# A change to a kernel

A Trainium2 kernel in raw Bass. Each change is traced through the code before it is run; then its result is given, and at the end why.

## The inputs

From the reference program:

~~~python
D_MODEL = 1024
BATCH = 1
SEQ = 512
DEPTH = 2
GRID_W = 64
CTX_LEN = 256
HEAD_DIM = 64
D_MIX = D_MODEL
W_SC = D_MIX // 4
W_CF = D_MIX // 4
W_GA = D_MIX // 4
W_WA = D_MIX - W_SC - W_CF - W_GA
N_HEADS_GA = W_GA // HEAD_DIM
N_KV_GA = N_HEADS_GA // 2
N_HEADS_WA = W_WA // HEAD_DIM
N_KV_WA = N_HEADS_WA // 2
SC_WIDTH = 3
CF_WIDTH = 31
WINDOW = 128
BLOCK = 128
ROPE_THETA = 10000.0
N_GROUPS = 4
N_PER_GROUP = 8
N_EXPERTS = N_GROUPS * N_PER_GROUP
TOP_K = 2
D_EXPERT = D_MODEL // 2
MOE_BLOCK = 128
NORM_EPS = 1e-6
NEG = -1e30
PROJ_SIZES = (W_SC, W_SC, W_SC, 2 * W_CF,
              W_GA, N_KV_GA * HEAD_DIM, N_KV_GA * HEAD_DIM,
              W_WA, N_KV_WA * HEAD_DIM, N_KV_WA * HEAD_DIM)
D_IN = sum(PROJ_SIZES)
kernel_name = 'hybrid_head_group_flow_block'
_drawn_inputs = setup_inputs
def setup_inputs(seed: int = 0) -> dict:
    key = jax.random.key(seed)
    ks = iter(jax.random.split(key, 27))
    L, D = DEPTH, D_MODEL
    def nrm(shape, scale):
        return jax.random.normal(next(ks), shape, jnp.float32) * scale
    def gain(shape):
        return 1.0 + nrm(shape, 0.05)
    return {
        'x': nrm((BATCH, SEQ, D), 1.0),
        'c': nrm((BATCH, D), 1.0),
        'ctx': nrm((BATCH, CTX_LEN, D), 1.0),
        'c_ctx': nrm((D,), 1.0),
        'mod_w': nrm((L, D, 6 * D), 0.5 * D ** -0.5),
        'mod_b': nrm((L, 6 * D), 0.02),
        'norm1_g': gain((L, D)),
        'norm2_g': gain((L, D)),
        'w_in': nrm((L, D, D_IN), D ** -0.5),
        'conv_a_w': nrm((L, SC_WIDTH, W_SC), SC_WIDTH ** -0.5),
        'conv_b_w': nrm((L, CF_WIDTH, W_CF), CF_WIDTH ** -0.5),
        'conv_b_b': nrm((L, W_CF), 0.02),
        'ln_b_g': gain((L, W_CF)),
        'ln_b_b': nrm((L, W_CF), 0.02),
        'qn_c_g': gain((L, HEAD_DIM)),
        'kn_c_g': gain((L, HEAD_DIM)),
        'qn_d_g': gain((L, HEAD_DIM)),
        'kn_d_g': gain((L, HEAD_DIM)),
        'sink_d': nrm((L, N_HEADS_WA), 0.5),
        'w_out': nrm((L, D_MIX, D), D_MIX ** -0.5),
        'rg_w': nrm((L, D, N_GROUPS), D ** -0.5),
        'rg_b': nrm((L, N_GROUPS), 0.01),
        're_w': nrm((L, D, N_EXPERTS), D ** -0.5),
        're_b': nrm((L, N_EXPERTS), 0.01),
        'e_gate': nrm((L, N_EXPERTS, D, D_EXPERT), D ** -0.5),
        'e_up': nrm((L, N_EXPERTS, D, D_EXPERT), D ** -0.5),
        'e_down': nrm((L, N_EXPERTS, D_EXPERT, D), D_EXPERT ** -0.5),
    }
def setup_inputs(seed=0):
    import zlib
    import numpy as np
    out = dict(_drawn_inputs(seed))
    spreads = {}
    factors = {'ctx': 2.824,
     'conv_b_b': 7.803,
     'ln_b_g': 5.269,
     'ln_b_b': 8.0,
     'qn_c_g': 8.0,
     'kn_c_g': 8.0,
     'qn_d_g': 8.0,
     'kn_d_g': 8.0,
     'sink_d': 8.0,
     'rg_b': 52.759,
     're_b': 6.211}
    for name, (base, spread) in spreads.items():
        noise = np.random.default_rng([zlib.crc32(name.encode()), seed]).standard_normal(out[name].shape)
        drawn = base * np.exp(spread * noise) if base else spread * noise
        out[name] = __import__('jax').numpy.asarray(drawn.astype(out[name].dtype))
    for name, factor in factors.items():
        out[name] = (out[name] * factor).astype(out[name].dtype)
    return out
~~~

## The kernel

This version passes the check below. Parts that the changes do not touch are left out, as marked.

~~~python
from contextlib import ExitStack
import concourse.bass as bass
from concourse import mybir
F32 = mybir.dt.float32
I32 = mybir.dt.int32
U32 = mybir.dt.uint32
ACT = mybir.ActivationFunctionType
ALU = mybir.AluOpType
AX = mybir.AxisListType
P = 128
D = 1024
KD = D // P
S = 512
C = 256
DEPTH = 2
XT, CT = S // P, C // P
NT = XT + CT
TOK = S + C
HD = 64
SCALE = HD ** -0.5
W_SC, W_CF, TAPS_A, TAPS_B = 256, 256, 3, 31
NG, NPG = 4, 8
NE = NG * NPG
DE = 512
B = 64
# ... lines 26 to 51 left out
def steps_before_attention(layer):
# ... lines 53 to 56 left out
    mod = [("mod", n) for n in range(12 * DEPTH)]
    steps, mod = mod[:MOD_FIRST], mod[MOD_FIRST:]
    for n, step in enumerate(conv + qkv):
        beside = 2 if n == 9 else 0 if n in (14, 15, 21) else 1
        steps += [step, *mod[:beside]]
        mod = mod[beside:]
    return steps
MOD_FIRST = 4
# ... lines 65 to 76 left out
        if chunk_of(layer, step) not in chunks:
# ... lines 78 to 82 left out
def hybrid_flow_block(nc, x, ctx_tokens, conditions, consts, smalls, rows, w_mod, w_in, w_out, w_router,
                      e_gate, e_up, e_down, out):
    stack = ExitStack()
    with stack:
# ... lines 87 to 90 left out
        def sems(name):
            return [sem(f"{name}{layer}") for layer in range(DEPTH)]
        h2_dram = [nc.dram_tensor(f"h2_dram{l}", ((TOK, S)[l] * 2, D // 2), F32, kind="Internal").ap() for l in range(DEPTH)]
        y_dram = [nc.dram_tensor(f"y_dram{l}", ((2 * (TOK, S)[l] + B) * 2, D // 2), F32, kind="Internal").ap() for l in range(DEPTH)]
        ring = sb("ring", [P, SLOTS, SLOT])
        xres = sb("xres", [P, NT, D])
        r1 = sb("r1", [P, 6144])
        r2 = sb("r2", [P, 6144])
        r3 = sb("r3", [P, 6144])
        const = sb("const", [P, N_CONST])
        small = sb("small", [P, DEPTH, N_SMALL])
        row = sb("row", [P, DEPTH, N_ROW])
        cond = sb("cond", [P, KD, 32])
        mod_row = sb("mod_row", [P, 512])
        mod = sb("mod", [P, DEPTH, 6 * KD, 2])
        amp = sb("amp", [P, 2, KD])
        ssq = sb("ssq", [P, NT])
        rstd = sb("rstd", [P, NT])
        qk_sum = sb("qk_sum", [P, 8])
        qk_std = sb("qk_std", [P, 8])
        qk_rstd = sb("qk_rstd", [P, 8])
        inverse = mod_row[:, 0:2 * P].rearrange("p (b n) -> p b n", b=2)
        inv_rows = mod_row[:, 2 * P:3 * P]
# ... lines 114 to 120 stand in the diff
        h2T = r1[:, 0:2048].rearrange("p (b k t) -> p b k t", b=2, k=KD)
        h2_tok = r1[:, 2048:4096].rearrange("p (b n) -> p b n", b=2)
        scratch = r1[:, 4096:5120].rearrange("p (b n) -> p b n", b=2)
        catT = r2[:, :].rearrange("p (k t) -> p k t", k=8)
        glu_w = 15 + S + 15 + C + 15
        glu = r2[:, 3072:3072 + 2 * glu_w].rearrange("p (i t) -> p i t", i=2)
        square = r2[:, 3072:3072 + 1536].rearrange("p (i t) -> p i t", i=2)
        qk = r2[:, 4704:5088]
        qk_tmp = r2[:, 5088:5472]
        ln_std = r2[:, 3072:3072 + TOK]
        xg = r2[:, 0:512]
        xgT = r2[:, 1024:1536].rearrange("p (j h t) -> p j h t", j=4, h=2)
        silu = r2[:, 1536:1792]
        hid = r2[:, 1792:2048]
        hidT = r2[:, 2048:2304].rearrange("p (j h t) -> p j h t", j=2, h=2)
        y_rows = r2[:, 2560:3072]
        xn = r3[:, :].rearrange("p (i n) -> p i n", i=NT)
        v_tok = r3[:, 0:1536].rearrange("p (i n) -> p i n", i=NT)
        qT = r3[:, 1536:4608].rearrange("p (i t) -> p i t", i=4)
        kT = r3[:, 4608:6144].rearrange("p (i t) -> p i t", i=2)
        cx_w = 1 + S + 1 + C + 1
        cx = r3[:, 1536:1536 + 2 * cx_w].rearrange("p (i t) -> p i t", i=2)
        conv_a = r3[:, 4608:6144].rearrange("p (i t) -> p i t", i=2)
# ... lines 144 to 152 stand in the diff
                n *= d
            v = r3[:, first:first + n]
            if len(dims) == 2:
                v = v.rearrange("p (a b) -> p a b", a=dims[0])
            if len(dims) == 3:
                v = v.rearrange("p (a b c) -> p a b c", a=dims[0], b=dims[1])
            return v
# ... lines 160 to 165 left out
        ident, ones = cst("ident"), cst("ones")
# ... lines 167 to 172 left out
        ps = stack.enter_context(nc.psum_tensor("ps", [P, 8, 512], F32))
        ps_flat = ps[:, :, :].rearrange("p b n -> p (b n)")
        consts_in = sem("consts_in")
        x_in = sem("x_in")
        first_half, second_half = sem("first_half"), sem("second_half")
        vec = sem("vector_step")
        act_step = sem("scalar_step")
        cond_ready = sem("cond_ready")
        mod_psum = sems("mod_psum")
# ... lines 182 to 188 stand in the diff
        qk_scaled, qk_ready, qkT_psum, qkT_ready = sems("qk_scaled"), sems("qk_ready"), sems("qkT_psum"), sems("qkT_ready")
        conv_done, ln_psum, ln_centred, ln_sq = sems("conv_done"), sems("ln_psum"), sems("ln_centred"), sems("ln_sq")
        ln_stds, ln_done = sems("ln_stds"), sems("ln_done")
        s_psum, neg_max, exp_done, sink_exp = sems("s_psum"), sems("neg_max"), sems("exp_done"), sems("sink_exp")
        pT_psum, pT_ready, o_psum, o_ready = sems("pT_psum"), sems("pT_ready"), sems("o_psum"), sems("o_ready")
        keys_zeroed, keys_padded = sems("keys_zeroed"), sems("keys_padded")
        inv_ready = sems("inv_ready")
        amp_ready, bc_psum, bc_ready = sems("amp_ready"), sems("bc_psum"), sems("bc_ready")
        out_psum, out_read, x_mid = sems("out_psum"), sems("out_read"), sems("x_mid")
        h2_ready, h2_stored = sems("h2_ready"), sems("h2_stored")
        h2T_psum, h2T_ready, logit_psum = sems("h2T_psum"), sems("h2T_ready"), sems("logit_psum")
        router_in = sem("router_in")
        route_exp, route_ask = sems("route_exp"), sems("route_ask")
        chosen, rank_psum, onehots, list_psum, route_done = (sems("chosen"), sems("rank_psum"), sems("onehots"),
                                                             sems("list_psum"), sems("route_done"))
        idx_copied, gathered, scattered = sems("idx_copied"), sems("gathered"), sems("scattered")
        gate_psum, up_psum, silu_ready, hid_ready = sems("gate_psum"), sems("up_psum"), sems("silu_ready"), sems("hid_ready")
        xgT_psum, xgT_ready, hidT_psum, hidT_ready = sems("xgT_psum"), sems("xgT_ready"), sems("hidT_psum"), sems("hidT_ready")
        y_psum, y_ready = sems("y_psum"), sems("y_ready")
        y_loaded = [sem(f"y_loaded_tile{i}_") for i in range(NT)]
        y_scaled, y_weighted, x_done = sems("y_scaled"), sems("y_weighted"), sems("x_done")
        out_stored = sem("out_stored")
        def tiles_of(layer):
            return NT if layer == 0 else XT
        def streams_of(layer):
            return [(0, 0, S), (1, S, C)][:2 if layer == 0 else 1]
        def key_tiles(layer, group, i):
            if i >= XT:
# ... lines 217 to 239 left out
        def turned_bank(n):
            return 7 if n < MOD_CONV else 1
        def slot_ap(n, width=512):
            return ring[:, n % SLOTS, 0:8 * width].rearrange("p (k n) -> p k n", k=8)
# ... lines 244 to 323 left out
        def _(pe):
# ... lines 325 to 327 left out
            def mod_sums(n):
                wait_chunk(chunk_index(0, ("mod", n)))
                if n >= 2:
                    pe.wait_ge(mod_rows, n - 1 if n <= MOD_CONV else n)
                w = slot_ap(chunk_index(0, ("mod", n)))
                for k in range(2):
                    for g in range(4):
                        mm = pe.matmul(ps[32 * g:32 * g + 32, mod_bank(n), :], cond[:, 2 * g + k, :], w[:, 2 * g + k, :],
                                       start=(k == 0), stop=(k == 1), tile_position=(0, 32 * g))
                mm.then_inc(mod_psum[n // 12], 1)
            def mod_turn(n):
                pe.wait_ge(mod_rows, n + 1)
                for t in range(4):
                    at = 8 * n + 2 * t
                    mm = pe.matmul(ps[:, turned_bank(n), at:at + 2], mod_row[:, t * P:(t + 1) * P], cst("select"),
# ... lines 343 to 364 stand in the diff
                    pe.wait_ge(conv_act[layer], at - 1)
                w = slot_ap(n, width)
                col = ct * P - first
# ... lines 368 to 374 stand in the diff
                pe.wait_ge(qk_ready[layer], u + 1)
                if u >= 2:
                    pe.wait_ge(qkT_ready[layer], u - 1)
                elif layer == 0:
                    pe.wait_ge(mod_rows, MOD_CONV)
                    pe.wait_ge(mod_ready, 3)
                for r in range(2 if is_full(layer, i) else 0):
                    pe.transpose(ps[:, 6 + u % 2, r * P:(r + 1) * P], qk[:, r * P:(r + 1) * P], ident)
                pe.transpose(ps[:, 6 + u % 2, 2 * P:3 * P], qk[:, 256:384], ident).then_inc(qkT_psum[layer], 1)
            def qkv_projection(layer, u):
                i = u % NT
                n = chunk_index(layer, ("qkv", u))
                if i == 0:
                    wait_chunk(n)
                if u >= 2:
                    pe.wait_ge(qk_scaled[layer], u - 1)
                elif layer == 0 and u == 1:
# ... lines 392 to 398 stand in the diff
                    qk_transposes(layer, u - 1)
            def ln_sums(layer, which):
                if which == 0:
                    pe.wait_ge(conv_done[layer], 2 * len(streams_of(layer)))
                    src = catT[:, 2:4, :]
                else:
                    pe.wait_ge(ln_sq[layer], 2)
                    src = square
                for j, t0, tn in streams_of(layer):
                    for i in range(2):
                        mm = pe.matmul(ps[:, 2 + j, 0:tn], ones, src[:, i, t0:t0 + tn], start=(i == 0), stop=(i == 1))
                mm.then_inc(ln_psum[layer], 1)
            def scores(layer, u, unit):
# ... lines 412 to 420 left out
                if w:
# ... lines 422 to 424 left out
                    if group == 1 and i < XT - 1:
# ... lines 426 to 429 left out
                pe.matmul(ps[:, bank + 1, 0:C], q, kT_pad[:, group, kv, S:TOK], start=True, stop=True).then_inc(s_psum[layer], 1)
            def attend(layer, u, unit, last_pT):
                i, group, kv, r = unit
                a, b = key_tiles(layer, group, i)
                tiles = list(range(a, b)) + list(range(XT, NT))
# ... lines 435 to 438 left out
                for n in range(len(tiles)):
                    at = 512 - w + n * P
                    mm = pe.transpose(ps_flat[:, 2048 + at:2048 + at + P], prob[:, u % 2, at:at + P], ident)
                mm.then_inc(pT_psum[layer], 1)
            def weigh(layer, pair, unit):
                i, group, kv, _ = unit
                a, b = key_tiles(layer, group, i)
                tiles = list(range(a, b)) + list(range(XT, NT))
# ... lines 447 to 450 left out
                for n, t in enumerate(tiles):
                    at = 512 - w + n * P
                    for r in range(2):
                        mm = pe.matmul(ps[r * HD:(r + 1) * HD, 6 + pair % 2, 0:P],
# ... lines 455 to 458 left out
                pe.transpose(ps[:, 6 + pair % 2, P:2 * P], inverse[:, pair % 2, :], ident).then_inc(o_psum[layer], 1)
# ... lines 460 to 477 left out
            def broadcast(layer, b):
                _, column, _, j = bc_list(layer)[b]
                if column is None:
                    pe.wait_ge(amp_ready[layer], 4)
                if b >= 2:
                    pe.wait_ge(bc_ready[layer], b - 1)
                for k in range(KD):
                    value = amp[:, j, k:k + 1] if column is None else mod[:, layer, column + k, j:j + 1]
                    mm = pe.transpose(ps_flat[:, bc_bank(b) * 512 + k * P:bc_bank(b) * 512 + (k + 1) * P],
                                      value.to_broadcast([P, P]), ident)
                mm.then_inc(bc_psum[layer], 1)
            def h2_transposes(layer, i):
# ... lines 490 to 492 left out
                for k in range(KD):
                    mm = pe.transpose(ps_flat[:, 2048 + k * P:2048 + (k + 1) * P], h2_tok[:, i % 2, k * P:(k + 1) * P], ident)
                mm.then_inc(h2T_psum[layer], 1)
            def logits(layer, i):
# ... lines 497 to 499 left out
                for k in range(KD):
                    mm = pe.matmul(ps[:, 6, i * 36:(i + 1) * 36], h2T[:, i % 2, k, :], router_w[:, k, :],
                                   start=(k == 0), stop=(k == KD - 1))
                mm.then_inc(logit_psum[layer], 1)
            def out_projection(layer):
# ... lines 505 to 510 left out
                for u in range(2 * tiles):
# ... lines 512 to 522 left out
                    mm.then_inc(out_psum[layer], 1)
# ... lines 524 to 535 left out
            def ranks(layer):
# ... lines 537 to 539 left out
                pe.matmul(ps[:, 0, 0:tiles * NE], cst("before"), picked[:, 0:tiles, :], start=True, stop=False)
# ... lines 541 to 544 left out
                mm.then_inc(rank_psum[layer], 1)
            def lists(layer):
# ... lines 547 to 551 left out
                mm.then_inc(list_psum[layer], 1)
            def experts(layer):
                def in_transposes():
                    for j in range(4):
                        mm = pe.transpose(ps[:, 4, j * P:(j + 1) * P], xg[:, j * P:(j + 1) * P], ident)
                    mm.then_inc(xgT_psum[layer], 1)
                def side_by_side(bank, width, x, w, k, last):
                    for g in range(2):
                        mm = pe.matmul(ps[g * B:(g + 1) * B, bank, 0:width], x, w[:, k, g * width:(g + 1) * width],
# ... lines 561 to 564 left out
                with pe.Fori(0, NE // 2) as pair:
                    for odd in range(2):
# ... lines 567 to 570 left out
                        with pe.Fori(first, end) as q:
                            pe.wait_ge(xgT_ready[layer], q + 1)
                            pe.wait_ge(first_half, loaded(n) + PAIR * pair)
                            for k in range(KD):
                                if k == KD // 2:
                                    pe.wait_ge(second_half, loaded(n) + PAIR * pair)
                                mm = side_by_side(0, DE // 2, xgT[:, k % 4, k // 4, :], gate, k, KD - 1)
                            mm.then_inc(gate_psum[layer], 1)
                            pe.wait_ge(first_half, loaded(n + 1) + PAIR * pair)
                            for k in range(KD):
                                if k == KD // 2:
                                    pe.wait_ge(second_half, loaded(n + 1) + PAIR * pair)
                                mm = side_by_side(1, DE // 2, xgT[:, k % 4, k // 4, :], up, k, KD - 1)
                            mm.then_inc(up_psum[layer], 1)
# ... lines 585 to 587 left out
                            for j in range(2):
                                mm = pe.transpose(ps[:, 2, j * P:(j + 1) * P], hid[:, j * P:(j + 1) * P], ident)
                            mm.then_inc(hidT_psum[layer], 1)
# ... lines 591 to 593 left out
                            for k in range(4):
                                if k == 2:
                                    pe.wait_ge(second_half, loaded(n + 2) + PAIR * pair)
                                mm = side_by_side(3, D // 2, hidT[:, k % 2, k // 2, :], down, k, 3)
                            mm.then_inc(y_psum[layer], 1)
            pe.wait_ge(consts_in, 80)
            pe.wait_ge(cond_ready, 1)
            for layer in range(DEPTH):
# ... lines 602 to 625 left out
                if layer == 0:
                    pe.wait_ge(mod_ready, 4)
# ... lines 628 to 638 left out
        def _(ve):
            steps = [0]
            def own(ins):
                steps[0] += 1
                ins.then_inc(vec, 1)
            def settle(back=0):
                ve.wait_ge(vec, steps[0] - back)
            def amplitude(layer, name, column, before):
                for j in range(2):
                    ins = nc.vector.scalar_tensor_tensor(out=amp[:, j, :], in0=mod[:, layer, column:column + KD, j],
                                                         scalar=1.0, in1=sml(layer, name), op0=ALU.add, op1=ALU.mult)
                    ins.then_inc(amp_ready[layer], 1)
                ve.wait_ge(amp_ready[layer], before + 2)
            def mod_copy(layer, first, end, n, turned):
                ve.wait_ge(mod_turned, turned)
                bias = sml(layer, "mod_b")[:, 4 * first:4 * end].unsqueeze(2).to_broadcast([P, 4 * (end - first), 2])
                at = 8 * (12 * layer + first)
# ... lines 656 to 673 stand in the diff
                        ins = nc.vector.memset(pads[0][:, :, at:at + pads[2]], 0.0)
                ins.then_inc(pads_ready[layer], 1)
                ve.wait_ge(pads_ready[layer], 1)
            def conv_a_group(layer):
                w = sml(layer, "conv_a")
                for i in range(2):
                    ve.wait_ge(conv_act[layer], CONV_ACT[2 + i])
                    ve.wait_ge(conv_psum[layer], CONV_AT[4 + i] + 1)
                    for j, t0, tn in streams_of(layer):
                        at = t0 + 1 + j
                        ins = nc.vector.tensor_tensor(cx[:, i, at:at + tn], cx[:, i, at:at + tn],
                                                      ps[:, (i % 2) * 2 + j, 0:tn], ALU.mult)
                    ins.then_inc(conv_mul[layer], 1)
                for i in range(2):
                    ve.wait_ge(conv_mul[layer], i + 1)
                    for tap in range(TAPS_A):
                        for j, t0, tn in streams_of(layer):
                            src = cx[:, i, t0 + j + tap:t0 + j + tap + tn]
                            dst = conv_a[:, i, t0:t0 + tn]
                            wt = w[:, i * TAPS_A + tap:i * TAPS_A + tap + 1]
                            if tap == 0:
                                own(nc.vector.tensor_scalar(dst, src, wt, None, ALU.mult))
                            else:
                                own(nc.vector.scalar_tensor_tensor(out=dst, in0=src, scalar=wt, in1=dst,
                                                                   op0=ALU.mult, op1=ALU.add))
                        settle()
                    for j, t0, tn in streams_of(layer):
                        own(nc.vector.tensor_tensor(catT[:, i, t0:t0 + tn], catT[:, i, t0:t0 + tn],
                                                    conv_a[:, i, t0:t0 + tn], ALU.mult))
            def glu_product(layer):
                for i in range(2):
                    ve.wait_ge(conv_act[layer], CONV_ACT[8 + i])
                    for j, t0, tn in streams_of(layer):
                        at = t0 + 15 * (1 + j)
# ... lines 708 to 710 left out
            def conv_b_tap(layer, tap):
                w = sml(layer, "conv_b")
                ns = len(streams_of(layer))
                for i in range(2):
                    if tap:
                        settle(0 if tap == TAPS_B - 1 else ns)
                    for j, t0, tn in streams_of(layer):
# ... lines 718 to 724 left out
                        ins = nc.vector.scalar_tensor_tensor(out=dst, in0=src, scalar=wt, in1=dst,
                                                             op0=ALU.mult, op1=ALU.add)
                        if tap == TAPS_B - 1:
                            ins.then_inc(conv_done[layer], 1)
                        else:
                            own(ins)
            def rotate(layer, u):
                group, i = divmod(u, NT)
                full = is_full(layer, i)
                c0 = 0 if full else 256
# ... lines 735 to 738 left out
                nc.vector.tensor_reduce(qk_sum[:, h0:6], qk_tmp[:, c0:384].rearrange("p (h d) -> p h d", d=HD),
                                        AX.X, ALU.add).then_inc(qk_sums[layer], 1)
# ... lines 741 to 752 left out
                nc.vector.tensor_tensor(heads[:, nh - 2:nh, :], bank[:, nh - 2:nh, :],
                                        qk_rstd[:, 4:6].unsqueeze(2).to_broadcast([P, 2, HD]),
                                        ALU.mult).then_inc(qk_scaled[layer], 1)
# ... lines 756 to 760 left out
                ins = nc.vector.tensor_tensor(heads[:, nh - 2:nh, :], heads[:, nh - 2:nh, :],
                                              gains[:, HD:2 * HD].unsqueeze(1).to_broadcast([P, 2, HD]), ALU.mult)
                if i >= XT:
                    ins.then_inc(qk_ready[layer], 1)
# ... lines 765 to 778 left out
                nc.vector.tensor_tensor(qk[:, :], qk[:, :], qk_tmp[:, :], ALU.add).then_inc(qk_ready[layer], 1)
# ... lines 780 to 786 left out
            def ln_centre(layer):
                ve.wait_ge(ln_psum[layer], 1)
                for i in range(2):
                    for j, t0, tn in streams_of(layer):
                        ins = nc.vector.scalar_tensor_tensor(out=catT[:, 2 + i, t0:t0 + tn], in0=ps[:, 2 + j, 0:tn],
                                                             scalar=-1.0 / W_CF, in1=catT[:, 2 + i, t0:t0 + tn],
                                                             op0=ALU.mult, op1=ALU.add)
                ins.then_inc(ln_centred[layer], 1)
            def ln_scale(layer):
# ... lines 796 to 799 left out
                for i in range(2):
                    nc.vector.tensor_tensor(catT[:, 2 + i, 0:n], catT[:, 2 + i, 0:n], ln_std[:, 0:n],
                                            ALU.mult).then_inc(ln_centred[layer], 1)
            def unit_max(layer, u, unit):
# ... lines 804 to 810 left out
                if group == 0:
                    ins = nc.vector.tensor_scalar(stat[:, u % 4, 0:1], stat[:, u % 4, 3:4], -SCALE, None, ALU.mult)
                else:
                    h = 2 * kv + r
                    ins = nc.vector.tensor_scalar(stat[:, u % 4, 0:1], stat[:, u % 4, 3:4], -SCALE,
                                                  nsink[:, layer, h:h + 1], ALU.mult, ALU.min)
                ins.then_inc(neg_max[layer], 1)
# ... lines 818 to 828 left out
            def pair_out(layer, pair, unit):
# ... lines 830 to 833 left out
                nc.vector.tensor_tensor(catT[:, 4 + 2 * group + kv, i * P:(i + 1) * P], ps[:, 6 + pair % 2, 0:P],
                                        inv_rows[:, :], ALU.mult).then_inc(o_ready[layer], 1)
# ... lines 836 to 846 left out
            def residual(layer, u):
                tiles = tiles_of(layer)
                c, i = divmod(u, tiles)
                j = 0 if i < XT else 1
                ve.wait_ge(out_psum[layer], u + 1)
                if u == 0:
                    ve.wait_ge(bc_ready[layer], bc_before(layer, "sh2"))
                cols = slice(c * 512, (c + 1) * 512)
                if u >= 2:
                    ve.wait_ge(x_mid[layer], u - 1)
                nc.vector.tensor_tensor(scratch[:, u % 2, :], ps[:, u % 2, :], g1_b[:, j, cols], ALU.mult).then_inc(out_read[layer], 1)
                ve.wait_ge(out_read[layer], u + 1)
# ... lines 859 to 865 stand in the diff
                settle()
                if i >= 2:
                    ve.wait_ge(h2T_psum[layer], i - 1)
                    ve.wait_ge(h2_stored[layer], 16 * (i - 1))
                own(nc.vector.scalar_tensor_tensor(out=h2_tok[:, i % 2, :], in0=xres[:, i, :], scalar=rstd[:, i:i + 1],
                                                   in1=amp2_b[:, j, :], op0=ALU.mult, op1=ALU.mult))
                settle()
                nc.vector.tensor_tensor(h2_tok[:, i % 2, :], h2_tok[:, i % 2, :], sh2_b[:, j, :],
                                        ALU.add).then_inc(h2_ready[layer], 1)
            def route(layer):
# ... lines 876 to 941 left out
                nc.vector.tensor_tensor(picked, one[0], one[1], ALU.add).then_inc(chosen[layer], 1)
# ... lines 943 to 990 left out
                for a in range(2 * t):
                    c, i = divmod(a, t)
                    own(nc.vector.tensor_scalar(hot_r[:, a, :], cst("slot"), dest_r[:, c, i:i + 1], None, ALU.is_equal))
                    nc.vector.tensor_scalar(hot_q[:, a, :], cst("slot")[:, 0:B], dest_q[:, c, i:i + 1], value[:, c, i:i + 1],
                                            ALU.is_equal, ALU.mult).then_inc(onehots[layer], 1)
# ... lines 996 to 1014 left out
                nc.vector.tensor_scalar(list_scatter[:, 0:MAXB + 1], empty[:, 0:MAXB + 1], 2.0, half, ALU.mult,
                                        ALU.add).then_inc(route_done[layer], 1)
                settle()
            def experts(layer):
# ... lines 1019 to 1024 left out
                with ve.Fori(0, blocks) as q:
                    ve.wait_ge(silu_ready[layer], q + 1)
                    ve.wait_ge(up_psum[layer], q + 1)
                    nc.vector.tensor_tensor(hid, silu, ps[:, 1, 0:256], ALU.mult).then_inc(hid_ready[layer], 1)
# ... lines 1029 to 1033 left out
            def combine(layer, i):
                j = 0 if i < XT else 1
                y = y_pair[i]
                ve.wait_ge(y_loaded[i], 16 * (layer + 1))
                ve.wait_ge(y_scaled[layer], i + 1)
                own(nc.vector.scalar_tensor_tensor(out=y[:, 0, :], in0=y[:, 1, :], scalar=gates[:, 1, i:i + 1],
                                                   in1=y[:, 0, :], op0=ALU.mult, op1=ALU.add))
                settle()
                nc.vector.tensor_tensor(y[:, 0, :], y[:, 0, :], g2_b[:, j, :], ALU.mult).then_inc(y_weighted[layer], 1)
# ... lines 1043 to 1058 stand in the diff
                    conv_b_tap(layer, tap)
                conv_a_group(layer)
                if layer == 0:
                    mod_copy(0, MOD_FIRST, 12, turned_bank(MOD_FIRST), MOD_CONV)
                    mod_copy(1, 0, MOD_CONV - 12, turned_bank(MOD_FIRST), MOD_CONV)
                for u in range(QKV_UNITS):
                    if layer == 0 and u == QKV_UNITS - 1:
                        mod_copy(1, MOD_CONV - 12, 12, turned_bank(MOD_CONV), 24)
# ... lines 1067 to 1074 left out
                amplitude(layer, "norm2", 4 * KD, 2)
                attention(layer)
                tiles = tiles_of(layer)
                for u in range(2 * tiles):
                    if u > tiles:
                        norm2(layer, u - tiles - 1)
                    residual(layer, u)
# ... lines 1082 to 1089 stand in the diff
            def own(ins):
                steps[0] += 1
                ins.then_inc(act_step, 1)
# ... lines 1093 to 1121 stand in the diff
                    ac.wait_ge(mod_turned, n)
                nc.scalar.copy(mod_row[:, :], ps[:, mod_bank(n), :]).then_inc(mod_rows, 1)
            def conv_copies(layer, tiles):
                for ct in tiles:
                    ac.wait_ge(conv_psum[layer], CONV_AT[ct] + 1)
                    if ct == 6:
                        ac.wait_ge(pads_ready[layer], 1)
                    i = ct % 2
                    for j, t0, tn in streams_of(layer):
                        src = ps[:, i * 2 + j, 0:tn]
                        if ct < 2:
                            ins = nc.scalar.copy(catT[:, i, t0:t0 + tn], src)
                        elif ct < 4:
                            ins = nc.scalar.copy(cx[:, i, t0 + 1 + j:t0 + 1 + j + tn], src)
                        elif ct < 8:
                            ins = nc.scalar.copy(glu[:, i, t0 + 15 * (1 + j):t0 + 15 * (1 + j) + tn], src)
                        else:
                            ins = nc.scalar.activation(catT[:, 2 + i, t0:t0 + tn], src, ACT.Sigmoid)
                    ins.then_inc(conv_act[layer], 1)
            def qkv_copies(layer, u):
                group, i = divmod(u, NT)
                full = is_full(layer, i)
                c0 = 0 if full else 256
# ... lines 1145 to 1151 left out
                nc.scalar.activation(qk_tmp[:, c0:384], ps[:, 4 + u % 2, c0:384], ACT.Square).then_inc(qk_square[layer], 1)
                ac.wait_ge(qk_sums[layer], u + 1)
                nc.scalar.activation(qk_std[:, h0:6], qk_sum[:, h0:6], ACT.Sqrt, bias=eps,
                                     scale=1.0 / HD).then_inc(qk_stds[layer], 1)
            def ln_squares(layer):
                n = S + (C if layer == 0 else 0)
                ac.wait_ge(ln_centred[layer], 1)
                for i in range(2):
                    nc.scalar.activation(square[:, i, 0:n], catT[:, 2 + i, 0:n], ACT.Square).then_inc(ln_sq[layer], 1)
            def ln_roots(layer):
                n = S + (C if layer == 0 else 0)
                ac.wait_ge(ln_psum[layer], 2)
                nc.scalar.activation(ln_std[:, 0:n], ps_flat[:, 1024:1024 + n], ACT.Sqrt, bias=eps,
                                     scale=1.0 / W_CF).then_inc(ln_stds[layer], 1)
            def ln_silu(layer):
                n = S + (C if layer == 0 else 0)
                for i in range(2):
                    ac.wait_ge(ln_centred[layer], i + 2)
                    nc.scalar.activation(catT[:, 2 + i, 0:n], catT[:, 2 + i, 0:n], ACT.Silu,
                                         bias=sml(layer, "ln_b")[:, i:i + 1],
                                         scale=sml(layer, "ln_g")[:, i:i + 1]).then_inc(ln_done[layer], 1)
            def unit_exp(layer, u, unit):
# ... lines 1174 to 1182 left out
                nc.scalar.activation(prob[:, u % 2, 512 - w:TOK], ps_flat[:, base + 512 - w:base + TOK], ACT.Exp,
                                     bias=stat[:, u % 4, 0:1], scale=SCALE,
                                     accum_out=stat[:, u % 4, 1:2]).then_inc(exp_done[layer], 1)
                if group == 1:
                    h = 2 * kv + r
                    nc.scalar.activation(stat[:, u % 4, 2:3], row[:, layer, 4 * HD + h:4 * HD + h + 1], ACT.Exp,
                                         bias=stat[:, u % 4, 0:1]).then_inc(sink_exp[layer], 1)
            def unit_pT(layer, u, unit):
# ... lines 1191 to 1196 left out
                nc.scalar.copy(probT[:, u % 2, 512 - w:TOK], ps_flat[:, 2048 + 512 - w:2048 + TOK]).then_inc(pT_ready[layer], 1)
# ... lines 1198 to 1215 left out
            def store_broadcasts(layer, first, end):
                for b in range(first, end):
                    _, _, dst, j = bc_list(layer)[b]
                    ac.wait_ge(bc_psum[layer], b + 1)
                    at = bc_bank(b) * 512
                    if dst is g2_b:
                        ac.wait_ge(logit_psum[layer], tiles_of(layer))
                    nc.scalar.copy(dst[:, j, :], ps_flat[:, at:at + 1024]).then_inc(bc_ready[layer], 1)
            def norm2(layer, i):
                tiles = tiles_of(layer)
                ac.wait_ge(x_mid[layer], tiles + i + 1)
# ... lines 1227 to 1231 left out
                nc.scalar.activation(rstd[:, i:i + 1], ssq[:, i:i + 1], ACT.Sqrt, bias=eps, scale=1.0 / D).then_inc(rms_std[layer], 1)
            def store_h2T(layer, i):
# ... lines 1234 to 1236 left out
                nc.scalar.copy(h2T[:, i % 2, :, :].rearrange("p k t -> p (k t)"), ps_flat[:, 2048:3072]).then_inc(h2T_ready[layer], 1)
            def experts(layer):
                ac.wait_ge(route_done[layer], 1)
                blocks = ac.value_load(blk_table[0:1, NE:NE + 1], min_val=1, max_val=MAXB)
                nc.scalar.copy(silu[:, 0:1], ssq[:, 0:1]).then_inc(y_ready[layer], 1)
# ... lines 1242 to 1254 left out
                    ac.wait_ge(scattered[layer], 16 * q)
                    rows_out()
            def combine(layer, i):
                y = y_pair[i][:, 0, :]
                ac.wait_ge(y_loaded[i], 16 * (layer + 1))
                nc.scalar.activation(y, y, ACT.Copy, scale=gates[:, 0, i:i + 1]).then_inc(y_scaled[layer], 1)
# ... lines 1261 to 1274 stand in the diff
                    if kind == "qkv":
                        qkv_copies(layer, n)
                        if n == LN_MEAN + 1:
                            ln_squares(layer)
                        if n == LN_VAR:
                            ln_roots(layer)
# ... lines 1281 to 1284 left out
                tiles = tiles_of(layer)
                for i in range(tiles):
# ... lines 1287 to 1289 left out
                store_h2T(layer, tiles - 1)
                store_broadcasts(layer, bc_before(layer, "g2"), len(bc_list(layer)))
                ac.wait_ge(route_ask[layer], 1)
                nc.scalar.activation(part(1092, NT, NG + 1)[:, 0:tiles, :], part(1062, NT, NG + 1)[:, 0:tiles, :],
                                     ACT.Exp).then_inc(route_exp[layer], 1)
                experts(layer)
                if layer == DEPTH - 1:
                    for i in range(tiles):
                        combine(layer, i)
        @block.gpsimd
        def _(po):
            count = po.alloc_register("count")
            count_in = po.alloc_register("count_in")
            po.dma_start(xres[:, 0:XT, :], x.rearrange("o (i p) n -> p (o i) n", p=P)).then_inc(x_in, 16)
            po.dma_start(xres[:, XT:NT, :], ctx_tokens.rearrange("o (i p) n -> p (o i) n", p=P)).then_inc(x_in, 16)
            for layer in range(DEPTH):
                tiles = tiles_of(layer)
# ... lines 1307 to 1360 left out
                for i in range(tiles):
                    po.wait_ge(y_weighted[layer], i + 1)
                    nc.gpsimd.tensor_tensor(xres[:, i, :], xres[:, i, :], y_pair[i][:, 0, :], ALU.add).then_inc(x_done[layer], 1)
                    if layer == DEPTH - 1:
                        po.wait_ge(x_done[layer], i + 1)
                        po.dma_start(out[0, i * P:(i + 1) * P, :], xres[:, i, :]).then_inc(out_stored, 16)
            po.wait_ge(out_stored, 16 * XT)
# ... lines 1368 to 1384 left out
    ac = (token % GRID_W).astype(np.float32)[:, None] * inv
# ... lines 1386 to 1407 left out
    for layer in range(DEPTH):
# ... lines 1409 to 1434 left out
~~~

## The check

Each version is built for the chip and then run in the instruction-level simulator with its race detector on. The run must end, and the outputs must be finite and agree with the reference within bounds. A version can fail by a data race, a semaphore race, a deadlock, NaN or inf, wrong values, a read of memory that it has not written, or a refusal by the build. The simulator fills memory that was never written with NaN and refuses most reads of bytes that still belong to an earlier tile.

## Change 1, to the kernel above

~~~diff
--- before.py
+++ after.py
@@ -114,7 +114,7 @@
         stat = sb("stat", [P, 4, 4])
         nsink = sb("nsink", [P, DEPTH, 4])
         router_w = sb("router_w", [P, KD, NG + NE])
-        h1T = r1[:, :].rearrange("p (k t) -> p k t", k=KD)
+        h1T = r1[:, :].rearrange("p (i k t) -> p i k t", i=NT, k=KD)
         prob = r1[:, 0:1536].rearrange("p (b n) -> p b n", b=2)
         probT = r1[:, 1536:3072].rearrange("p (b n) -> p b n", b=2)
         kT_pad = r1[:, 3072:6144].rearrange("p (g kv t) -> p g kv t", g=2, kv=2)
@@ -144,9 +144,9 @@
         g1_b = r3[:, 0:2048].rearrange("p (j n) -> p j n", j=2)
         amp2_b = r3[:, 2048:4096].rearrange("p (j n) -> p j n", j=2)
         sh2_b = r3[:, 4096:6144].rearrange("p (j n) -> p j n", j=2)
-        g2_b = r1[:, 0:2048].rearrange("p (j n) -> p j n", j=2)
+        g2_b = r1[:, 4096:6144].rearrange("p (j n) -> p j n", j=2)
         y_pair = [v.rearrange("p (c n) -> p c n", c=2) for v in (
-            r1[:, 2048:4096], r1[:, 4096:6144], r2[:, 0:2048], r2[:, 2048:4096], r2[:, 4096:6144], r3[:, 4096:6144])]
+            r1[:, 0:2048], r1[:, 2048:4096], r2[:, 0:2048], r2[:, 2048:4096], r2[:, 4096:6144], r3[:, 4096:6144])]
         def part(first, *dims):
             n = 1
             for d in dims:
@@ -182,7 +182,7 @@
         mod_rows, mod_turned, mod_ready = sem("mod_rows"), sem("mod_turned"), sem("mod_ready")
         xn_ready = sems("xn_ready")
         rms_std = sems("rms_std")
-        h1_psum, h1_lat, h1_ctx = sems("h1_psum"), sems("h1_lat"), sems("h1_ctx")
+        h1_psum, h1_act, h1_vec = sems("h1_psum"), sems("h1_act"), sems("h1_vec")
         conv_psum, conv_act, conv_mul = sems("conv_psum"), sems("conv_act"), sems("conv_mul")
         pads_ready = sems("pads_ready")
         qkv_psum, qk_square, qk_sums, qk_stds = sems("qkv_psum"), sems("qk_square"), sems("qk_sums"), sems("qk_stds")
@@ -343,22 +343,22 @@
                                    start=True, stop=True)
                 mm.then_inc(mod_turned, 1)
             def h1_transposes(layer):
-                pe.wait_ge(xn_ready[layer], NT)
-                for k in range(KD):
-                    if k >= 2:
-                        pe.wait_ge(h1_lat[layer], k - 1)
-                        pe.wait_ge(h1_ctx[layer], k - 1)
-                    for i in range(NT):
-                        mm = pe.transpose(ps_flat[:, (k % 2) * 1024 + i * P:(k % 2) * 1024 + (i + 1) * P],
-                                          xn[:, i, k * P:(k + 1) * P], ident)
+                for i in range(NT):
+                    pe.wait_ge(xn_ready[layer], i + 1)
+                    if i >= 2:
+                        pe.wait_ge(h1_act[layer], i - 1)
+                        pe.wait_ge(h1_vec[layer], i - 1)
+                    for k in range(KD):
+                        at = i % 2 * 1024 + k * P
+                        mm = pe.transpose(ps_flat[:, at:at + P], xn[:, i, k * P:(k + 1) * P], ident)
                     mm.then_inc(h1_psum[layer], 1)
             def conv_projection(layer, ct):
                 _, _, first, width = chunk_of(layer, ("conv", ct))
                 n = chunk_index(layer, ("conv", ct))
                 at = CONV_AT[ct]
                 if at == 0:
-                    pe.wait_ge(h1_lat[layer], KD)
-                    pe.wait_ge(h1_ctx[layer], KD)
+                    pe.wait_ge(h1_act[layer], NT)
+                    pe.wait_ge(h1_vec[layer], NT)
                 if at % 4 == 0:
                     wait_chunk(n)
                 if at >= 2:
@@ -368,7 +368,7 @@
                 for j, t0, tn in streams_of(layer):
                     for k in range(KD):
                         mm = pe.matmul(ps[:, (ct % 2) * 2 + j, 0:tn], w[:, k, col:col + P],
-                                       h1T[:, k, t0:t0 + tn], start=(k == 0), stop=(k == KD - 1))
+                                       h1T[:, t0 // P:(t0 + tn) // P, k, :], start=(k == 0), stop=(k == KD - 1))
                 mm.then_inc(conv_psum[layer], 1)
             def qk_transposes(layer, u):
                 i = u % NT
@@ -392,7 +392,7 @@
                     pe.wait_ge(mod_rows, MOD_CONV)
                 c0 = 0 if is_full(layer, i) else 256
                 for k in range(KD):
-                    mm = pe.matmul(ps[:, 4 + u % 2, c0:512], h1T[:, k, i * P:(i + 1) * P], slot_ap(n)[:, k, c0:512],
+                    mm = pe.matmul(ps[:, 4 + u % 2, c0:512], h1T[:, i, k, :], slot_ap(n)[:, k, c0:512],
                                    start=(k == 0), stop=(k == KD - 1))
                 mm.then_inc(qkv_psum[layer], 1)
                 if u >= 1:
@@ -656,18 +656,39 @@
                 nc.vector.tensor_tensor(mod[:, layer, 4 * first:4 * end, :],
                                         ps[:, n, at:at + 8 * (end - first)].rearrange("p (t j) -> p t j", j=2), bias,
                                         ALU.add).then_inc(mod_ready, 1)
-            def scale_tokens(layer):
-                ve.wait_ge(rms_std[layer], 1)
-                own(nc.vector.reciprocal(rstd[:, :], rstd[:, :]))
-                settle()
-                for i in range(NT):
-                    nc.vector.tensor_scalar(xn[:, i, :], xres[:, i, :], rstd[:, i:i + 1], None,
-                                            ALU.mult).then_inc(xn_ready[layer], 1)
-            def h1_context(layer):
-                for k in range(KD):
-                    ve.wait_ge(h1_psum[layer], k + 1)
-                    nc.vector.tensor_scalar(h1T[:, k, S:TOK], ps[:, (k % 2) * 2 + 1, 0:C], amp[:, 1, k:k + 1],
-                                            mod[:, layer, k, 1:2], ALU.mult, ALU.add).then_inc(h1_ctx[layer], 1)
+            def scale_tokens(layer, i):
+                ve.wait_ge(rms_std[layer], i + 1)
+                own(nc.vector.reciprocal(rstd[:, i:i + 1], rstd[:, i:i + 1]))
+                settle()
+                nc.vector.tensor_scalar(xn[:, i, :], xres[:, i, :], rstd[:, i:i + 1], None,
+                                        ALU.mult).then_inc(xn_ready[layer], 1)
+            def modulate(layer, i):
+                ve.wait_ge(h1_psum[layer], i + 1)
+                j = 0 if i < XT else 1
+                for k in range(KD // 2, KD):
+                    at = i % 2 * 1024 + k * P
+                    ins = nc.vector.tensor_scalar(h1T[:, i, k, :], ps_flat[:, at:at + P], amp[:, j, k:k + 1],
+                                                  mod[:, layer, k, j:j + 1], ALU.mult, ALU.add)
+                ins.then_inc(h1_vec[layer], 1)
+            def tokens_in(layer):
+                if layer == 0:
+                    for i in range(NT):
+                        scale_tokens(layer, i)
+                    mod_copy(0, 0, MOD_FIRST, turned_bank(0), MOD_FIRST)
+                    ve.wait_ge(mod_ready, 1)
+                    amplitude(layer, "norm1", KD, 0)
+                    for i in range(NT):
+                        modulate(layer, i)
+                    return
+                ve.wait_ge(mod_ready, 4)
+                amplitude(layer, "norm1", KD, 0)
+                for n in range(NT + 3):
+                    if n < NT:
+                        combine(layer - 1, n)
+                    if 2 <= n < NT + 2:
+                        scale_tokens(layer, n - 2)
+                    if n >= 3:
+                        modulate(layer, n - 3)
             def clear_pads(layer):
                 for pads in ((cx, (0, 1 + S, 2 + S + C), 1), (glu, (0, 15 + S, 30 + S + C), 15)):
                     for at in pads[1]:
@@ -859,7 +880,7 @@
                 nc.vector.tensor_tensor(xres[:, i, cols], xres[:, i, cols], scratch[:, u % 2, :], ALU.add).then_inc(x_mid[layer], 1)
             def norm2(layer, i):
                 j = 0 if i < XT else 1
-                ve.wait_ge(rms_std[layer], i + 2)
+                ve.wait_ge(rms_std[layer], NT + i + 1)
                 if i == 0:
                     ve.wait_ge(bc_ready[layer], bc_before(layer, "g2"))
                 own(nc.vector.reciprocal(rstd[:, i:i + 1], rstd[:, i:i + 1]))
@@ -1043,16 +1064,7 @@
             ve.wait_ge(consts_in, 80)
             for layer in range(DEPTH):
                 own(nc.vector.tensor_scalar(nsink[:, layer, :], row[:, layer, 4 * HD:4 * HD + 4], -1.0, None, ALU.mult))
-                if layer == 0:
-                    scale_tokens(layer)
-                    mod_copy(0, 0, MOD_FIRST, turned_bank(0), MOD_FIRST)
-                    ve.wait_ge(mod_ready, 1)
-                    amplitude(layer, "norm1", KD, 0)
-                else:
-                    ve.wait_ge(mod_ready, 4)
-                    amplitude(layer, "norm1", KD, 0)
-                    scale_tokens(layer)
-                h1_context(layer)
+                tokens_in(layer)
                 clear_pads(layer)
                 glu_product(layer)
                 for tap in range(TAPS_EARLY):
@@ -1082,8 +1094,9 @@
                 norm2(layer, tiles - 1)
                 route(layer)
                 experts(layer)
-                for i in range(tiles):
-                    combine(layer, i)
+                if layer == DEPTH - 1:
+                    for i in range(tiles):
+                        combine(layer, i)
         @block.scalar
         def _(ac):
             steps = [0]
@@ -1093,29 +1106,40 @@
             def settle():
                 ac.wait_ge(act_step, steps[0])
             eps = cst("eps")
-            def rms_of_tokens(layer):
-                for i in range(NT):
-                    if layer == 0:
-                        if i == 0:
-                            ac.wait_ge(x_in, 32)
-                    else:
-                        if i + 1 < NT:
-                            if i == 0:
-                                combine(layer - 1, 0)
-                            combine(layer - 1, i + 1)
-                        ac.wait_ge(x_done[layer - 1], i + 1)
-                        if i == 4:
-                            settle()
-                    own(nc.scalar.activation(xn[:, i % 4 if layer else i, :], xres[:, i, :], ACT.Square, accum_out=ssq[:, i:i + 1]))
-                settle()
-                nc.scalar.activation(rstd[:, :], ssq[:, :], ACT.Sqrt, bias=eps, scale=1.0 / D).then_inc(rms_std[layer], 1)
-            def h1_latents(layer):
-                for k in range(KD):
-                    ac.wait_ge(h1_psum[layer], k + 1)
-                    if k == 0:
-                        ac.wait_ge(amp_ready[layer], 2)
-                    nc.scalar.activation(h1T[:, k, 0:S], ps[:, (k % 2) * 2, :], ACT.Identity, bias=mod[:, layer, k, 0:1],
-                                         scale=amp[:, 0, k:k + 1]).then_inc(h1_lat[layer], 1)
+            def rms_of_tokens(layer, i):
+                if layer == 0:
+                    if i == 0:
+                        ac.wait_ge(x_in, 32)
+                    squares = xn[:, i, :]
+                else:
+                    ac.wait_ge(x_done[layer - 1], i + 1)
+                    squares = y_pair[i][:, 1, :]
+                own(nc.scalar.activation(squares, xres[:, i, :], ACT.Square, accum_out=ssq[:, i:i + 1]))
+                settle()
+                nc.scalar.activation(rstd[:, i:i + 1], ssq[:, i:i + 1], ACT.Sqrt, bias=eps,
+                                     scale=1.0 / D).then_inc(rms_std[layer], 1)
+            def modulate(layer, i):
+                ac.wait_ge(h1_psum[layer], i + 1)
+                j = 0 if i < XT else 1
+                if i == 0:
+                    ac.wait_ge(amp_ready[layer], 2)
+                for k in range(KD // 2):
+                    at = i % 2 * 1024 + k * P
+                    ins = nc.scalar.activation(h1T[:, i, k, :], ps_flat[:, at:at + P], ACT.Identity,
+                                               bias=mod[:, layer, k, j:j + 1], scale=amp[:, j, k:k + 1])
+                ins.then_inc(h1_act[layer], 1)
+            def tokens_in(layer):
+                if layer == 0:
+                    for i in range(NT):
+                        rms_of_tokens(layer, i)
+                    return
+                for n in range(NT + 3):
+                    if n < NT:
+                        combine(layer - 1, n)
+                    if 2 <= n < NT + 2:
+                        rms_of_tokens(layer, n - 2)
+                    if n >= 3:
+                        modulate(layer, n - 3)
             def mod_sums(n):
                 ac.wait_ge(mod_psum[n // 12], n % 12 + 1)
                 if n >= 1:
@@ -1261,14 +1285,15 @@
             ac.wait_ge(consts_in, 80)
             nc.scalar.activation(cond[:, :, :], cond[:, :, :], ACT.Silu).then_inc(cond_ready, 1)
             for layer in range(DEPTH):
-                rms_of_tokens(layer)
-                started = False
+                tokens_in(layer)
+                started = layer > 0
                 for kind, n in steps_before_attention(layer):
                     if kind == "mod":
                         mod_sums(n)
                         continue
                     if not started:
-                        h1_latents(layer)
+                        for i in range(NT):
+                            modulate(layer, i)
                         started = True
                     if kind == "conv" and n in CONV_ACT:
                         conv_copies(layer, [n])
~~~

### Trace

1. Hunks in order.
 - `h1T`: r1 becomes tile-major, so tile i is r1[1024i : 1024i+1024].
 - `g2_b` moves to r1[4096:6144]; `y_pair[0]` and `[1]` move to r1[0:2048] and r1[2048:4096].
 - `h1_lat`/`h1_ctx` are replaced by `h1_act`/`h1_vec`.
 - `h1_transposes`: loops over tiles and uses banks 0-1 or 2-3 by i%2. `conv_projection` and `qkv_projection` index the new layout.
 - Vector: `scale_tokens` and `modulate` go per tile, and a new `tokens_in` interleaves layer 0's `combine` with layer 1's norm.
 - `norm2` waits for `NT + i + 1`. The main loop and the tail `combine` change.
 - Scalar: `rms_of_tokens` goes per tile with squares in `y_pair[i][:, 1, :]`; `modulate` and `tokens_in` are added, and `started = layer > 0`.

2. Index check. h1T is 6·8·128 = 6144 columns, which fills r1 exactly. Stream 0 reads tiles 0:4, 4·128 = 512 columns; stream 1 (t0=512, tn=256) reads tiles 4:6, 256 columns. The moving operand keeps partitions in dim 0, and the later dims step along the row. Element counts match `0:tn` of one bank. Token order is preserved.

3. Does PSUM collide in `h1_transposes`? Tile 0 uses columns 0..1023: k 0-3 lie in bank 0, k 4-7 in bank 1. Scalar reads k 0-3 and Vector k 4-7, so the readers never share a bank; tile 1 uses banks 2 and 3 alike. Tile 2 rewrites banks 0-1 after `h1_act >= 1` and `h1_vec >= 1`; tile 5 waits for 4 of each, meaning tile 3 was read. Each increment sits on the last of four instructions, and the Trainium skill describes the Scalar and Vector queues as strict FIFO. `conv_projection` waits for NT = 6 of both. Closed.

4. Semaphore counts. `rms_std` gets six increments from `tokens_in`, so `norm2(0)` waits for 7, the seventh. The reciprocal in `scale_tokens(i)` waits for `i + 1` and is settled before its use. `xn_ready` reaches 6, matching `i + 1` on the PE. `amp_ready >= 2` is waited for by Scalar's tile 0 and inside Vector's `amplitude`. Consistent.

5. Can layer 1's interleave block itself? Scalar n=2: `combine(2)`, then `rms_of_tokens(0)` needs `x_done >= 1`, fed by Vector's `combine(0)` and the Pool add. Vector n=2: `scale_tokens(0)` needs `rms_std >= 1`, from that Scalar trip. Scalar n=3: `combine(3)` precedes `modulate(0)`, which needs the PE's tile 0, which needs `xn_ready >= 1` from Vector n=2. Vector n=4 needs `y_scaled >= 5`, issued by Scalar n=4 after that modulate. At n=8 only `modulate(5)` remains. No cycle on the printed lines.

6. Is `g2_b` in r1[4096:6144] safe when filled? `scratch` occupies r1[4096:5120]. Scalar's `norm2` has waited for all of `x_mid`, whose increments follow the last scratch reads, and the store also waits for `logit_psum`. Closed. When `y_pair[0]` and `[1]` are loaded over h2T and h2_tok is decided in omitted Pool lines.

7. Does `modulate` overwrite g2_b or y_pair too early in r1? `modulate(0)` writes r1[0:1024], y_pair[0]'s first half, after `h1_psum >= 1`; that chains back through `xn_ready`, `rms_std` and `x_done >= 1` to the Pool add of tile 0. `modulate(2)` writes r1[2048:3072], y_pair[1], after a chain holding `x_done >= 3`. `modulate(4)` writes g2_b j=0, used by `combine(0..3)`; its chain holds `x_done >= 5`. `modulate(5)` writes j=1, used by `combine(4)` and `(5)`; its chain holds `x_done >= 6`. All ordered.

8. Do the squares clash? `rms_of_tokens(i)` writes `y_pair[i][:, 1, :]`, last read by Vector's `combine(i)`; `x_done >= i + 1` follows `y_weighted`. For i=5 that is r3[5120:6144], overwritten later by `xn[:, 5, :]` after `rms_std >= 6`. Ordered.

9. Could xn destroy `gates` while later combines need them? Its definition is omitted. The old code wrote squares to xn[0] through xn[3] before its `combine(5)`, and y_pair[5] held r3[4096:6144], so gates cannot have been living in r3. Closed by `xn[:, i % 4 if layer else i, :]`.

10. Does xn overlap a y_pair that is still in use? xn tile i is r3[1024i : 1024i+1024], and `y_pair[5]` is `r3[:, 4096:6144]`. So `xn[:, 4, :]` and `y_pair[5][:, 0, :]` are both r3[4096:5120]. Vector trip n=5 ends `combine(5)`, whose last multiply leaves `y[:, 0, :]` there and raises `y_weighted` to 6 (after which that trip runs `scale_tokens(3)` and `modulate(2)`). Pool then runs `nc.gpsimd.tensor_tensor(xres[:, i, :], xres[:, i, :], y_pair[i][:, 0, :], ALU.add)` with i=5, reading r3[4096:5120] and raising `x_done` to 6.

11. What orders that Pool read before Vector trip n=6? `scale_tokens(4)` waits only for `rms_std >= 5`. Scalar's fifth increment comes from `rms_of_tokens(4)`, which waits for `x_done >= 5`: the Pool add of tile 4, not 5. The PE chain reached by then gives only tiles up to 2, through `modulate(2)`. `x_done >= 6` is first awaited in Scalar's `rms_of_tokens(5)` at n=7. Thus Vector may write xn tile 4 over r3[4096:5120] while Pool still reads it for tile 5. Same-engine order on Vector does not hold Pool back.

12. The removed code closed this: a single `rms_std` increment came after Scalar had waited for `x_done` of all six tiles, and Vector waited for it before writing any xn. Its squares also avoided r3[4096:6144]. The lag of two trips covers neighbouring tiles, but tile 4 lands on tile 5's buffer, only one tile ahead.

13. Ranking. The certain finding is an unordered write-after-read between Vector and Pool on r3[4096:5120] at the start of layer 1. If the timing falls badly, tile 5 of xres would also be corrupted, but the race detector needs only the missing order. Counts, banks and trip order hold, so no deadlock should precede it. The forecast is a data race.

Verdict before the run: it fails with a data race (chance of passing: 5 in 100).

### Result

The version failed with a data race.

~~~text
RaceCondition: Single-core race (core 0)
WRITE(r3) without proper synchronization with prior op READ(r3) which is Pool instruction #184, but this WRITE is only synchronized with Pool instructions through #183.
Prior Instruction I-7524 :  PL TensorTensor wait:S[y_weighted0]>=6 out=[dt.float32@xres_set+5120:[[6144, 128], [1, 1024]]] in=[dt.float32@xres_set+5120:[[6144, 128], [1, 1024]], dt.float32@r3_set+4096:[[6144, 128], [1, 1024]]] op=AluOpType.add  update:S[x_done0]++1
Current Instruction I-5292 : DVE TensorScalarPtr wait:S[vector_step]>=424 out=[dt.float32@r3_set+4096:[[6144, 128], [1, 1024]]] in=[dt.float32@xres_set+4096:[[6144, 128], [1, 1024]], dt.float32@rstd_set+4:[[6, 128], [1, 1]]] op0=AluOpType.mult reverse0=False op1=AluOpType.bypass reverse1=False apply_transpose=False is_tensor_scalar_addr=False is_scalar_tensor_tensor=False is_tensor_tensor_scan=False negate_second_output=False  update:S[xn_ready1]++1
~~~

## Trying a fix

Step 11 found this: the WRITE is `scale_tokens(1, 4)` on r3[4096:5120], and Pool instruction #184 is tile 5's add, with `y_weighted0` >= 6. Synchronization through #183 is tile 4's add. The write needs `x_done[0] >= 6`; the other xn tiles need nothing more.

~~~diff
--- before.py
+++ after.py
@@ -659,4 +659,6 @@
             def scale_tokens(layer, i):
                 ve.wait_ge(rms_std[layer], i + 1)
+                if layer > 0 and i == 4:
+                    ve.wait_ge(x_done[layer - 1], NT)
                 own(nc.vector.reciprocal(rstd[:, i:i + 1], rstd[:, i:i + 1]))
                 settle()
~~~

The wait puts Pool's last read before xn tile 4. It cannot block: Vector finished `combine(0, 5)` one trip earlier, so `y_weighted` reaches 6 and Pool needs nothing from trip 6. `x_done[0]` ends at exactly NT, so no later increment disturbs the wait. The h1T, g2_b and squares chains hold as recounted. What remains is a hidden fault in left-out Pool loads or later in layer 1. Chance of passing: 87 in 100.

The patched version passed the check.

The run confirms that the wait closes the race without blocking; the patched version was not run on a chip. The patch cures the fault: x_done reaches 6 only when Pool has read r3[4096:5120]. It gives up an overlap: at trip 6 `scale_tokens(4)` and the `modulate(3)` behind it can no longer run beside the Pool add of tile 5. Scalar's `rms_of_tokens(4)` is another place for the same wait, before it raises `rms_std`.

## Why change 1 failed

The rule, from the code and the message, is that a write over a buffer whose last reader is on another engine must be ordered behind that read, by a wait or a chain of waits that covers it. Before the change the single `rms_std` increment, raised after Scalar's waits for `x_done` of all six tiles, protected these bytes. A chip would be exposed too (not run): the Trainium skill's architecture overview says that engines run in parallel and that unsynced access to the same memory is a real hazard.

The trace in hindsight. The forecast of a data race was right, and steps 10 and 11 decided it. Step 12 named the removed protection correctly, but one clause of it is false: the lag of two trips does not cover neighbouring tiles, since `scale_tokens(i)` is ordered only behind the Pool adds through tile i, and tile 5 is the neighbour of tile 4. Step 6 left the loading of `y_pair[0]` and `[1]` to omitted Pool lines, and step 5 kept to printed lines. The pass of the patched version settles, in the simulator, the doubts of steps 2 to 9: the indices, banks, counts, trip order, `g2_b`, the squares and `gates`. The trace named no second fault, and the run showed none.

To carry over. When one wait for all tiles is split into per-tile waits, list for each tile whose buffer its new write overlaps, and check that the wait covers that buffer's last reader, which may belong to a later tile.
